# A change to a kernel

A Trainium2 kernel in Tile for eight cores. Each change is traced through the code before it is run; then its result is given, and at the end why.

## The inputs

From the reference program:

~~~python
D_MODEL = 1024
BATCH = 1
SEQ = 512
DEPTH = 1
SSD_HEADS = 16
SSD_HEAD_DIM = 64
SSD_INNER = SSD_HEADS * SSD_HEAD_DIM
SSD_GROUPS = 2
SSD_STATE = 128
SSD_CONV_DIM = SSD_INNER + 2 * SSD_GROUPS * SSD_STATE
CONV_WIDTH = 4
SSD_CHUNK = 128
ATT_HEADS = 8
ATT_KV_HEADS = 2
ATT_HEAD_DIM = 64
ATT_WIDTH = ATT_HEADS * ATT_HEAD_DIM
IDX_HEADS = 4
IDX_HEAD_DIM = 64
TOPK_MAX = 256
Q_BLOCK = 128
POOL_WINDOWS = (2, 4, 8, 16)
POOL_GROUPS = 4
POOL_GROUP_DIM = 128
POOL_WIDTH = POOL_GROUPS * POOL_GROUP_DIM
N_BRANCH = 3
FFN_HIDDEN = ((8 * D_MODEL // 3 + 255) // 256) * 256
EPS = 1e-6
IN_SIZES = (SSD_INNER, SSD_CONV_DIM, SSD_HEADS, ATT_WIDTH, ATT_KV_HEADS * ATT_HEAD_DIM, ATT_KV_HEADS * ATT_HEAD_DIM, IDX_HEADS * IDX_HEAD_DIM, IDX_HEAD_DIM, IDX_HEADS, POOL_WIDTH, N_BRANCH * D_MODEL)
kernel_name = "hybrid_ssd_dsa_pool_gated_block"
_first_inputs = setup_float32
_narrow_inputs = setup_float32
~~~

The reference program's inputs, by name, type and shape, before any split over the cores:

~~~text
x: bfloat16 [1, 512, 1024]
norm1_w: bfloat16 [1, 1024]
w_in: bfloat16 [1, 1024, 7252]
conv_w: bfloat16 [1, 4, 1536]
conv_b: bfloat16 [1, 1536]
dt_bias: bfloat16 [1, 16]
a_log: bfloat16 [1, 16]
d_skip: bfloat16 [1, 16]
ssd_norm_w: bfloat16 [1, 1024]
pool_w: bfloat16 [1, 4, 128, 128]
pool_scale: bfloat16 [1, 512]
w_up_ssd: bfloat16 [1, 1024, 1024]
w_up_attn: bfloat16 [1, 512, 1024]
w_up_pool: bfloat16 [1, 512, 1024]
w_out: bfloat16 [1, 1024, 1024]
norm2_w: bfloat16 [1, 1024]
w_ffn_in: bfloat16 [1, 1024, 5632]
w_ffn_out: bfloat16 [1, 2816, 1024]
final_norm_w: bfloat16 [1024]
~~~

## The kernel

This version passes the check below. Parts that the changes do not touch are left out, as marked.

~~~python
import concourse.bass as bass
import concourse.tile as tile
from concourse import mybir
F32 = mybir.dt.float32
BF = mybir.dt.bfloat16
ALU = mybir.AluOpType
ACTF = mybir.ActivationFunctionType
AX = mybir.AxisListType
ET = mybir.EngineType
D = 1024
T = 512
EPS = 1e-6
NEG = -1e30
Z0, X0, B0, C0, DT0, Q0, K0, V0, QI0, KI0, WI0, U0, G0 = (
    0, 1024, 2048, 2304, 2560, 2576, 3088, 3216, 3344, 3600, 3664, 3668, 4180)
FH = 2816
FS = FH // 8
MT = ((0, 128), (128, 128), (256, 96))
NB = 10
SEGO = (0, 512, 896, 1152)
def input_shard_spec():
    return {}
def kernel(tc, ins, outs):
# ... lines 24 to 27 left out
    out = outs[0][0]
    mm = nc.tensor.matmul
    vec_, act_, pool_ = nc.vector, nc.scalar, nc.gpsimd
    with (
# ... lines 32 to 34 left out
        tc.sbuf_pool(name="act", bufs=1) as act,
        tc.psum_pool(name="ps", bufs=6) as ps,
        tc.psum_pool(name="pt", bufs=2) as pt,
    ):
        def bank(name, dt=F32, n=512):
            return ps.tile([128, n], dt, name=name, tag="mm")
        def v8(p):
            return p[:].rearrange("p (m q) -> p m q", m=8)
        rG = act.tile([128, 8, 3, 64], BF, name="rG")
        rP = act.tile([128, 8, 64], BF, name="rP")
        rA2 = act.tile([128, 8, 64], BF, name="rA2")
        rE1 = act.tile([128, 3, 8, 64], BF, name="rE1")
        rE2 = act.tile([128, 2, 8, 64], BF, name="rE2")
        with tc.collective(replica_groups=groups, shared_outs=[rG[:], rP[:], rA2[:], rE1[:], rE2[:]], sems=6) as cc:
            sG, sP, sA2, sE1, sKV, sE2 = cc.sems
            def r128(v):
                return v.rearrange("(k p) -> k p", p=128)
            def wsl(c0, n):
                return w_in[:, bass.ds(c0, n)].rearrange("(k p) n -> p k n", p=128)
            chain = []
            def ld(o, i, after=None):
                d = nc.sync.dma_start(out=o, in_=i)
                prev = after if after is not None else (chain[-4] if len(chain) >= 4 else None)
                if prev is not None:
                    tc.add_manual_dep(d.ins, prev.ins.name, mybir.DependencyInfo(mybir.DependencyClass.Sync, mybir.DependencyReason.DATA),
                                      reason="queue depth")
                chain.append(d)
            def wld(name, c0, n, parts=2, after=None):
                t = wts.tile([128, 8, n], BF, name=name)
                src = wsl(c0, n)
                q = 8 // parts
                for i in range(parts):
                    ld(t[:, q * i:q * i + q, :], src[:, q * i:q * i + q, :], after)
                return t
            wqi = wts.tile([128, 8, 324], BF, name="wqi")
            xx = act.tile([128, 4, D], BF, name="xx")
            act_.dma_start(out=xx[:, 0, :], in_=x[0:128, :])
            w1r = cst.tile([8, 128], BF, name="w1r")
            act_.dma_start(out=w1r[:], in_=r128(ins["norm1_w"][0]))
            pid_sp = nc.sync.partition_id()
            pid_g = nc.gpsimd.partition_id()
            ug = pid_sp // 2
            x0 = act.tile([67, D], BF, name="x0")
            nc.sync.dma_start(out=x0[3:67, :], in_=x[bass.ds(pid_sp * 64, 64), :])
            nc.sync.dma_start(out=x0[0:3, :], in_=x[bass.ds((pid_sp + 7) % 8 * 64 + 61, 3), :])
            nc.sync.dma_start(out=xx[:, 1, :], in_=x[128:256, :])
            nc.sync.dma_start(out=wqi[:], in_=wsl(QI0, 324))
            for n in (2, 3):
                nc.sync.dma_start(out=xx[:, n, :], in_=x[128 * n:128 * n + 128, :])
            rows = cst.tile([26, 128], BF, name="rows")
            cw, cb = ins["conv_w"][0], ins["conv_b"]
            for t in range(4):
                nc.sync.dma_start(out=rows[4 + 4 * t:8 + 4 * t, :], in_=cw[:, 1024 + 128 * t:1152 + 128 * t])
            nc.sync.dma_start(out=rows[21:25, :], in_=cb[0, 1024:1536].rearrange("(t c) -> t c", t=4))
            nc.sync.dma_start(out=rows[0:4, :], in_=cw[:, bass.ds(pid_sp * 128, 128)])
            nc.sync.dma_start(out=rows[20:21, :], in_=cb[:, bass.ds(pid_sp * 128, 128)])
            nc.sync.dma_start(out=rows[25:26, :], in_=ins["pool_scale"][:, bass.ds(ug * 128, 128)])
            wBC = wts.tile([128, 8, 512], BF, name="wBC")
            bcs = wsl(B0, 512)
            ld(wBC[:, 0:2, :], bcs[:, 0:2, :])
            h2 = cst.tile([128, 6], BF, name="h2")
            for i, nm in enumerate(("dt_bias", "a_log", "d_skip")):
                nc.sync.dma_start(out=h2[:, 2 * i:2 * i + 2], in_=ins[nm][:, bass.ds(pid_sp * 2, 2)].to_broadcast([128, 2]))
            zrow = cst.tile([128, T], BF, name="zrow")
            vec_.memset(zrow[:], 0.0)
            epsc = cst.tile([128, 1], F32, name="epsc")
            vec_.memset(epsc[:], EPS)
            oneb = cst.tile([128, 128], BF, name="oneb")
            vec_.memset(oneb[:], 1.0)
            onem = cst.tile([128, 128], BF, name="onem")
            vec_.memset(onem[:], 1.0 / D)
            def rsqrt(o, i, tmp):
                act_.activation(out=tmp, in_=i, func=ACTF.Sqrt, bias=epsc[:i.shape[0]])
                vec_.reciprocal(out=o, in_=tmp)
            def warm(n):
                p = pt.tile([128, T], F32, name="warm", tag="tr")
                for _ in range(n):
                    mm(p[:], lhsT=oneb[:], rhs=zrow[:], start=True, stop=True)
            one_f = cst.tile([128, 128], F32, name="one_f")
            pool_.memset(one_f[:], 1.0)
            idf = cst.tile([128, 128], F32, name="idf")
            pool_.affine_select(out=idf[:], in_=one_f[:], compare_op=ALU.is_equal, fill=0.0, base=0,
                                pattern=[[-1, 128]], channel_multiplier=1)
            idb = cst.tile([128, 128], BF, name="idb")
            pool_.tensor_copy(out=idb[:], in_=idf[:])
            tb = cst.tile([128, 2], F32, name="tb")
            act_.activation(out=tb[:, 0:1], in_=epsc[:], func=ACTF.Sqrt)
            ftab = cst.tile([67, 8], F32, name="ftab")
            pool_.memset(ftab[:], 1.0)
            pool_.memset(ftab[0:3, 0:1], 0.0)
            flag = cst.tile([67, 1], F32, name="flag")
            pool_.tensor_copy(out=flag[:], in_=ftab[:, bass.ds(pid_g, 1)])
            dup = cst.tile([128, 128], BF, name="dup")
            for a in range(2):
                dv = dup[64 * a:64 * a + 64, :].rearrange("k (b c l) -> k c b l", b=4, c=2)
                for b in range(2):
                    pool_.tensor_copy(out=dv[:, b], in_=idf[64 * a:64 * a + 64, 64 * a:64 * a + 64].rearrange("k (b l) -> k b l", b=4))
            qibd = act.tile([128, 2, 128], BF, name="qibd")
            pool_.memset(qibd[:], 0.0)
            which = cst.tile([1, 128], F32, name="which")
            pool_.iota(which[:].rearrange("p (b c l) -> p b c l", b=4, c=2), pattern=[[0, 4], [1, 2], [0, 16]], base=1, channel_multiplier=0,
                       allow_small_or_imprecise_dtypes=True)
            band = cst.tile([64, 960], BF, name="band")
            pool_.memset(band[:], 0.0)
            pool_.affine_select(out=band[:], in_=band[:], compare_op=ALU.is_ge, fill=NEG, base=448,
                                pattern=[[-1, 960]], channel_multiplier=1)
            pows = cst.tile([128, NB], F32, name="pows")
            for i in range(NB):
                vec_.memset(pows[:, i:i + 1], 1.0625 * 3.0 ** -(i + 1))
            warm(8)
            vps = pt.tile([128, 64], BF, name="vps", tag="tr")
            nc.tensor.transpose(vps[:, 0:8], w1r[:, :], idb[:8, :8])
            w1 = cst.tile([128, 8], F32, name="w1")
            vec_.tensor_copy(out=w1[:], in_=vps[:, 0:8])
            warm(2)
            ssq = act.tile([128, 5, 2], F32, name="ssq")
            rstd = act.tile([128, 5], F32, name="rstd")
            rms = act.tile([128, 5], F32, name="rms")
            def sq_act(src, n, c):
                jk = act.tile([128, D], BF, name="jk", tag="segd", bufs=2)
                act_.activation(out=jk[:src.shape[0], :src.shape[1]], in_=src, func=ACTF.Square, scale=1.0 / 32.0, accum_out=ssq[:src.shape[0], n, c:c + 1])
            def sq_vec(src, n, c):
                jk = act.tile([128, D], BF, name="jk", tag="segd", bufs=2)
                return vec_.scalar_tensor_tensor(out=jk[:src.shape[0], :src.shape[1]], in0=src, scalar=1.0 / D, in1=src,
                                          op0=ALU.mult, op1=ALU.mult, accum_out=ssq[:src.shape[0], n, c:c + 1])
            sq_act(x0[:, 0:512], 4, 0)
            sq_vec(x0[:, 512:], 4, 1)
            vec_.tensor_tensor(out=ssq[:67, 4, 0:1], in0=ssq[:67, 4, 0:1], in1=ssq[:67, 4, 1:2], op=ALU.add)
            act_.activation(out=rms[:67, 4:5], in_=ssq[:67, 4, 0:1], func=ACTF.Sqrt, bias=epsc[:67])
            sq_act(xx[:, 0, :], 0, 0)
            sq_act(xx[:, 1, :], 1, 0)
            xop = pt.tile([128, 8, 68], BF, name="xop", tag="tr")
            for k in range(8):
                nc.tensor.transpose(xop[:, k, 0:67], x0[:, k * 128:(k + 1) * 128], idb[:67, :67])
            xoT = act.tile([128, 8, 64], BF, name="xoT")
            vec_.reciprocal(out=rstd[:67, 4:5], in_=rms[:67, 4:5])
            x0n = act.tile([67, D], BF, name="x0n", tag="L", bufs=2)
            vec_.tensor_scalar(out=x0n[:], in0=x0[:], scalar1=rstd[:67, 4:5], scalar2=flag[:], op0=ALU.mult, op1=ALU.mult)
            vec_.tensor_copy(out=xoT[:], in_=xop[:, :, 3:67])
            xwp = pt.tile([128, 8, 68], BF, name="xwp", tag="tr")
            for k in range(8):
                nc.tensor.transpose(xwp[:, k, 0:67], x0n[:, k * 128:(k + 1) * 128], idb[:67, :67])
            xw = act.tile([128, 8, 68], BF, name="xw")
            for h in range(2):
                sl = slice(4 * h, 4 * h + 4)
                vec_.tensor_tensor(out=xw[:, sl, 0:67], in0=xwp[:, sl, 0:67], in1=w1[:, sl].unsqueeze(2).to_broadcast([128, 4, 67]), op=ALU.mult)
            xo = xw[:, :, 3:67]
            def rst(a):
                sl = slice(2 * a, 2 * a + 2)
                act_.activation(out=rms[:, sl], in_=ssq[:, sl, 0], func=ACTF.Sqrt, bias=epsc[:])
            def scale(a):
                sl = slice(2 * a, 2 * a + 2)
                vec_.reciprocal(out=rstd[:, sl], in_=rms[:, sl])
                for n in (2 * a, 2 * a + 1):
                    vec_.tensor_scalar(out=xx[:, n, :], in0=xx[:, n, :], scalar1=rstd[:, n:n + 1], scalar2=None, op0=ALU.mult)
            rst(0)
            sq_act(xx[:, 2, :], 2, 0)
            sE1t = act.tile([128, 3, 64], BF, name="sE1t")
            e1 = bank("e1")
            for a in range(2):
                for k in range(8):
                    mm(e1[64 * a:64 * a + 64, 0:64], lhsT=wqi[:, k, 256:320], rhs=xo[:, k, :], start=(k == 0), stop=(k == 7))
            e1c = vec_.tensor_copy(out=sE1t[:, 0, :], in_=e1[:, 0:64])
            cc.remote_dma_broadcast_einops(rE1[:, 0], sE1t[:, 0], remote_sem=sE1, repeat="R P F -> S P R F")
            scale(0)
            for i in range(1, 4):
                ld(wBC[:, 2 * i:2 * i + 2, :], bcs[:, 2 * i:2 * i + 2, :], e1c if i == 1 else None)
            cmr = cst.tile([64, 512], BF, name="cmr")
            pool_.tensor_copy(out=cmr[:], in_=band[:, bass.ds(448 - pid_g * 64, 512)])
            qip = bank("qip")
            for i in range(2):
                for k in range(8):
                    mm(qip[:, i * 64:(i + 1) * 64], lhsT=wqi[:, k, i * 128:(i + 1) * 128], rhs=xo[:, k, :], start=(k == 0), stop=(k == 7))
            for a in range(2):
                for k in range(8):
                    mm(qip[64 * a:64 * a + 64, 128:132], lhsT=xo[:, k, :], rhs=wqi[:, k, 320:324], start=(k == 0), stop=(k == 7))
            x3sq = sq_vec(xx[:, 3, :], 3, 0)
            wi = act.tile([128, 2], F32, name="wi")
            vec_.tensor_copy(out=wi[0:64, :], in_=qip[0:64, 128:132:2])
            vec_.tensor_copy(out=wi[64:128, :], in_=qip[64:128, 129:132:2])
            wx = wld("wx", pid_sp * 128 + X0, 128)
            wkv = wts.tile([128, 8, 386], BF, name="wkv")
# ... lines 217 to 221 left out
            rows2 = cst.tile([24, 128], BF, name="rows2")
            for i, nm in enumerate((ins["norm2_w"][0], ins["final_norm_w"], ins["ssd_norm_w"][0])):
                nc.sync.dma_start(out=rows2[8 * i:8 * i + 8, :], in_=r128(nm))
            wq = wts.tile([128, 8, 512], BF, name="wq", tag="wq")
            for h in range(4):
                ld(wq[:, 2 * h:2 * h + 2, :], wsl(Q0, 512)[:, 2 * h:2 * h + 2, :])
            wz = wld("wz", pid_sp * 128 + Z0, 128)
            pw = wts.tile([128, 128], BF, name="pw")
            nc.sync.dma_start(out=pw[:], in_=ins["pool_w"][0].rearrange("g c d -> (g c) d")[bass.ds(ug * 128, 128), :])
            wg = wld("wg", pid_sp * 384 + G0, 384, 4)
            wpa = wts.tile([128, 8, D], BF, name="wpa")
            for h in range(4):
                ld(wpa[:, h, :], ins["w_up_pool"][0][128 * h:128 * h + 128, :])
            for gg in range(2):
                for h in range(2):
                    ld(wpa[64 * gg:64 * gg + 64, 4 + 2 * h:6 + 2 * h, :],
                       ins["w_up_attn"][0][256 * gg + 128 * h:256 * gg + 128 * h + 128, :].rearrange("(i p) n -> p i n", p=64))
            wup, wua = wpa[:, 0:4], wpa[:, 4:8]
            def wfull(name, src):
                t = wts.tile([128, 8, D], BF, name=name)
                for q in range(8):
                    ld(t[:, q, :], src[128 * q:128 * q + 128, :])
                return t
            wus = wfull("wus", ins["w_up_ssd"][0])
            wo = wfull("wo", ins["w_out"][0])
            wfi = wts.tile([128, 8, 2, FS], BF, name="wfi")
            wfo = wts.tile([128, 3, D], BF, name="wfo", tag="wq")
            def ldfi(q, after=None):
                for ab in (1, 0):
                    ld(wfi[:, 4 * q:4 * q + 4, ab, :],
                       ins["w_ffn_in"][0][512 * q:512 * q + 512, bass.ds(pid_sp * FS + ab * FH, FS)].rearrange("(k p) n -> p k n", p=128), after)
            def ldfo():
                for i, (o, n) in enumerate(MT):
                    ld(wfo[:n, i, :], ins["w_ffn_out"][0][bass.ds(pid_sp * FS + o, n), :])
            ldfi(0)
            ldfi(1)
            ldfo()
            wcp = pt.tile([128, 64], F32, name="wcp", tag="tr")
            mm(wcp[:, 0:1], lhsT=which[0:1, :], rhs=one_f[0:1, 0:1], start=True, stop=True)
            wcol = cst.tile([128, 1], F32, name="wcol")
            act_.copy(out=wcol[:], in_=wcp[:, 0:1])
            vps2 = pt.tile([128, 64], BF, name="vps2", tag="tr")
            nc.tensor.transpose(vps2[:, 0:26], rows[:, :], idb[:26, :26])
            vec = cst.tile([128, 26], F32, name="vec")
            act_.copy(out=vec[:], in_=vps2[:, 0:26])
            pad = act.tile([128, T + 3], BF, name="pad")
            pool_.memset(pad[:, 0:3], 0.0)
            diag = act.tile([128, 20, 128], BF, name="diag")
            for i in (1, 2, 3, 4, 0):
                sl = slice(4 * i, 4 * i + 4)
                pool_.tensor_tensor(out=diag[:, sl, :], in0=idb[:].unsqueeze(1).to_broadcast([128, 4, 128]),
                                    in1=vec[:, sl].unsqueeze(2).to_broadcast([128, 4, 128]), op=ALU.mult)
            qv = qip[:, 0:128].rearrange("p (i q) -> p i q", i=2)
            act_.copy(out=qibd[0:64, :, 0:64], in_=qv[0:64])
            act_.copy(out=qibd[64:128, :, 64:128], in_=qv[64:128])
            rst(1)
            act_.activation(out=tb[:, 1:2], in_=epsc[:], func=ACTF.Silu)
            xT = act.tile([128, 8, T], BF, name="xT", tag="R8")
            xtp = [ps.tile([128, 2, T], BF, name="xtp", tag="mm") for _ in range(4)]
            for n in (0, 1):
                for k in range(8):
                    nc.tensor.transpose(xtp[k // 2][:, k % 2, n * 128:(n + 1) * 128], xx[:, n, k * 128:(k + 1) * 128], idb[:])
            scale(1)
            for b in range(4):
                for k in (2 * b, 2 * b + 1):
                    for n in (2, 3):
                        nc.tensor.transpose(xtp[b][:, k % 2, n * 128:(n + 1) * 128], xx[:, n, k * 128:(k + 1) * 128], idb[:])
            def xev(b):
                for k in (2 * b, 2 * b + 1):
                    if b % 2:
                        act_.activation(out=xT[:, k, :], in_=xtp[b][:, k % 2, :], func=ACTF.Copy, scale=w1[:, k:k + 1])
                    else:
                        vec_.tensor_scalar(out=xT[:, k, :], in0=xtp[b][:, k % 2, :], scalar1=w1[:, k:k + 1], scalar2=None, op0=ALU.mult)
            cmp_ = pt.tile([128, T], F32, name="cmp", tag="tr")
            mm(cmp_[:], lhsT=dup[0:64, :], rhs=cmr[:], start=True, stop=True)
            etp = pt.tile([128, 128], BF, name="etp", tag="tr")
            nc.tensor.transpose(etp[:], dup[:], idb[:])
            cmask = cst.tile([128, 512], BF, name="cmask")
            act_.copy(out=cmask[:], in_=cmp_[:])
            et = cst.tile([128, 128], BF, name="et")
            act_.mul(out=et[:], in_=etp[:], mul=0.5)
            xev(0)
            xev(1)
            xev(3)
            cc.wait_inc(sE1, 16, acquire=[rE1[:, 0]])
            kiT = rE1[:, 0].rearrange("p r f -> p (r f)")
            rs = []
            for i in range(2):
                sp = bank("sp")
                mm(sp[:], lhsT=qibd[:, i, :], rhs=kiT, start=True, stop=True)
                r = act.tile([128, T], BF, name=f"relu{i}")
                vec_.tensor_scalar(out=r[:], in0=sp[:], scalar1=0.0, scalar2=wi[:, i:i + 1], op0=ALU.max, op1=ALU.mult)
                rs.append(r)
            xev(2)
            def proj(w, name, n=128):
                p = bank(name)
                for k in range(8):
                    mm(p[:n, :], lhsT=w(k), rhs=xT[:, k, :], start=(k == 0), stop=(k == 7))
                return p
            sE2t = act.tile([128, 8, 2, 64], BF, name="sE2t")
            def bc(t):
                p = bank("bc")
                for k in range(8):
                    mm(p[:, 0:67], lhsT=wBC[:, k, 128 * t:128 * t + 128], rhs=xw[:, k, 0:67], start=(k == 0), stop=(k == 7))
                bp = act.tile([128, 67], BF, name=f"bp{t}")
                act_.copy(out=bp[:], in_=p[:, 0:67])
                return bp
            def bconv(t, bp):
                p = bank("bcv")
                for j in range(4):
                    mm(p[:, 0:64], lhsT=diag[:, 4 + 4 * t + j, :], rhs=bp[:, j:j + 64], start=(j == 0), stop=(j == 3))
                gsl = slice(4 * (t % 2), 4 * (t % 2) + 4)
                act_.activation(out=sE2t[:, gsl, t // 2, :], in_=p[:, 0:64].unsqueeze(1).to_broadcast([128, 4, 64]), func=ACTF.Silu,
                                bias=vec[:, 21 + t:22 + t])
            c0, c1 = bc(0), bc(1)
            scp = bank("scp")
            for i in range(2):
                mm(scp[:], lhsT=dup[:], rhs=rs[i][:], start=(i == 0), stop=(i == 1))
            score = act.tile([128, T], F32, name="score")
            vec_.tensor_tensor(out=score[:], in0=scp[:], in1=cmask[:], op=ALU.add)
            c2, c3 = bc(2), bc(3)
            amask = act.tile([128, T], BF, name="amask")
            def search():
                mnx = act.tile([128, 4], F32, name="mnx")
                vec_.reduce_max(out=mnx[:, 0:1], in_=score[:], axis=AX.X)
                vec_.tensor_reduce(out=mnx[:, 1:2], in_=scp[:], axis=AX.X, op=ALU.min)
                vec_.tensor_tensor(out=mnx[:, 2:3], in0=mnx[:, 0:1], in1=mnx[:, 1:2], op=ALU.subtract)
                yield
                stp = act.tile([128, NB], F32, name="stp")
                off = act.tile([128, NB], F32, name="off")
                vec_.tensor_scalar(out=stp[:], in0=pows[:], scalar1=mnx[:, 2:3], scalar2=None, op0=ALU.mult)
                vec_.tensor_scalar(out=off[:], in0=stp[:], scalar1=wcol[:], scalar2=None, op0=ALU.mult)
                lo = act.tile([128, NB + 1], F32, name="lo")
                up = act.tile([128, NB + 1], F32, name="up")
                own = act.tile([128, NB + 1], F32, name="own")
                md = act.tile([128, NB + 1], F32, name="md")
                cnt = act.tile([128, NB], F32, name="cnt")
                oth = act.tile([128, NB], F32, name="oth")
                vec_.memset(up[:, 0:1], 0.0)
                vec_.scalar_tensor_tensor(out=lo[:, 0:1], in0=stp[:, 0:1], scalar=-3.0, in1=mnx[:, 0:1], op0=ALU.mult, op1=ALU.add)
                vec_.tensor_tensor(out=md[:, 0:1], in0=lo[:, 0:1], in1=off[:, 0:1], op=ALU.add)
                yield
                ge = act.tile([128, T], BF, name="ge")
                for i in range(NB):
                    vec_.scalar_tensor_tensor(out=ge[:], in0=score[:], scalar=up[:, i:i + 1], in1=md[:, i:i + 1].to_broadcast([128, T]),
# ... lines 367 to 382 left out
            def tick(n):
                for _ in range(2 * n):
                    next(se, None)
            tri = cst.tile([128, 512], BF, name="tri")
# ... lines 387 to 389 left out
            neg = cst.tile([128, 128], BF, name="neg")
# ... lines 391 to 394 left out
            xdt = act.tile([128, 2, 4, 128], BF, name="xdt")
            pool_.memset(xdt[:], 0.0)
            qbd = act.tile([128, 4, 128], BF, name="qbd")
            pool_.memset(qbd[:], 0.0)
            dcol = act.tile([128, 1], F32, name="dcol")
            pool_.tensor_copy(out=dcol[0:64, :], in_=h2[0:64, 4:5])
            pool_.tensor_copy(out=dcol[64:128, :], in_=h2[64:128, 5:6])
            wins = cst.tile([128, 4], F32, name="wins")
            for i in range(4):
                pool_.memset(wins[:, i:i + 1], float(2 << i))
            win = cst.tile([128, 1], F32, name="win")
            pool_.tensor_copy(out=win[:], in_=wins[:, bass.ds(pid_g // 2, 1)])
            dif = cst.tile([128, 144], F32, name="dif")
            pool_.iota(dif[:], pattern=[[1, 144]], base=0, channel_multiplier=-1, allow_small_or_imprecise_dtypes=True)
            inw = cst.tile([128, 144], F32, name="inw")
            pool_.tensor_scalar(out=inw[:], in0=dif[:], scalar1=win[:], scalar2=None, op0=ALU.is_lt)
            pool_.affine_select(out=inw[:], in_=inw[:], compare_op=ALU.is_ge, fill=0.0, base=0,
                                pattern=[[1, 144]], channel_multiplier=-1)
            cnts = cst.tile([128, 2], F32, name="cnts")
            pool_.iota(cnts[:, 0:1], pattern=[[0, 1]], base=1, channel_multiplier=1, allow_small_or_imprecise_dtypes=True)
            pool_.tensor_scalar(out=cnts[:, 0:1], in0=cnts[:, 0:1], scalar1=win[:], scalar2=None, op0=ALU.min)
            pool_.tensor_copy(out=cnts[:, 1:2], in_=win[:])
            pbd = cst.tile([128, 2, 144], BF, name="pbd")
            dcn = cst.tile([128, 128], F32, name="dcn")
# ... lines 419 to 422 left out
            ict = cst.tile([128, 17], F32, name="ict")
            pool_.iota(ict[:, 0:16], pattern=[[1, 16]], base=1, channel_multiplier=0, allow_small_or_imprecise_dtypes=True)
            pool_.tensor_scalar(out=ict[:, 0:16], in0=ict[:, 0:16], scalar1=win[:], scalar2=None, op0=ALU.min)
            pool_.tensor_copy(out=ict[:, 16:17], in_=win[:])
            p = proj(lambda k: wx[:, k, :], "xbc")
            act_.copy(out=pad[:, 3:], in_=p[:])
            for t, bp in enumerate((c0, c1, c2, c3)):
                bconv(t, bp)
            for t in range(2):
                cc.remote_dma_broadcast_einops(rE2[:, t], sE2t[:, :, t, :], remote_sem=sE2, rearrange="R P S F -> S P R F")
            us = act.tile([128, 4, 128], BF, name="us")
            dt = act.tile([128, 4, 2], F32, name="dt")
            vps_ = []
            def du(c):
                vp = bank("vp")
                for k in range(8):
                    mm(vp[:, 0:130], lhsT=xT[:, k, c * 128:(c + 1) * 128], rhs=wkv[:, k, 256:386], start=(k == 0), stop=False)
                mm(vp[:, 0:2], lhsT=idb[:], rhs=h2[:, 0:2], start=False, stop=True)
                vps_.append(vp)
            e2 = bank("e2")
            for t in range(2):
                for k in range(8):
                    mm(e2[:, 64 * t:64 * t + 64], lhsT=wkv[:, k, 128 * t:128 * t + 128], rhs=xo[:, k, :], start=(k == 0), stop=(k == 7))
            act_.copy(out=sE1t[:, 1:3, :], in_=e2[:, 0:128].rearrange("p (t q) -> p t q", t=2))
            for t in (1, 2):
                cc.remote_dma_broadcast_einops(rE1[:, t], sE1t[:, t], remote_sem=sKV, repeat="R P F -> S P R F")
            p = bank("cv")
            for j in range(4):
                mm(p[:], lhsT=diag[:, j, :], rhs=pad[:, j:j + T], start=(j == 0), stop=(j == 3))
            xs = act.tile([128, T], BF, name="xs")
            act_.activation(out=xs[:], in_=p[:], func=ACTF.Silu, bias=vec[:, 20:21])
# ... lines 454 to 458 left out
            ea = act.tile([128, 2], F32, name="ea")
            act_.activation(out=ea[:], in_=h2[:, 2:4], func=ACTF.Exp)
            ah = act.tile([128, 4, 2], BF, name="ah")
            for j in range(2):
                act_.activation(out=ah[:, :, j], in_=dt[:, :, j], func=ACTF.Copy, scale=ea[:, j:j + 1])
            for c in range(4):
                act_.copy(out=us[:, c, :], in_=vps_[c][:, 2:130])
            tp = pt.tile([128, T], BF, name="tpx", tag="tr")
            for c in range(4):
                nc.tensor.transpose(tp[:, c * 128:(c + 1) * 128], xs[:, c * 128:(c + 1) * 128], idb[:])
            vps3 = pt.tile([128, 64], BF, name="vps3", tag="tr")
            nc.tensor.transpose(vps3[:, 0:24], rows2[:, :], idb[:24, :24])
            vec2 = cst.tile([128, 24], F32, name="vec2")
            act_.copy(out=vec2[:], in_=vps3[:, 0:24])
            w2h = act.tile([128, 8], F32, name="w2h")
            pool_.tensor_scalar(out=w2h[:], in0=vec2[:, 0:8], scalar1=0.5, scalar2=None, op0=ALU.mult)
            id2 = cst.tile([128, 128], BF, name="id2")
# ... lines 476 to 481 left out
            for a in range(2):
                for b in range(2):
                    act_.mul(out=qbd[64 * a:64 * a + 64, b:4:2, 64 * a:64 * a + 64],
                             in_=qp[64 * b:64 * b + 64, 128 * a:128 * a + 128].rearrange("p (i q) -> p i q", i=2), mul=0.125)
            acp = bank("acp")
            acv = acp[:, 0:8].rearrange("p (c j) -> p c j", c=4)
            mm(acv, lhsT=tri[:, 0:128], rhs=ah[:], start=True, stop=False)
            for c in range(3):
                mm(acv[:, c + 1:4, :], lhsT=oneb[:], rhs=ah[:, c:c + 1, :].to_broadcast([128, 3 - c, 2]), start=False, stop=False)
            mm(acp[:, 8:16], lhsT=tri[:, 0:128], rhs=ah[:].rearrange("p c j -> p (c j)"), start=False, stop=True)
            nac = act.tile([128, 16], F32, name="nac")
            act_.copy(out=nac[:], in_=acp[:, 0:16])
            nacs, nacl = [nac[:, 8 * i:8 * i + 8].rearrange("p (c j) -> p c j", c=4) for i in range(2)]
            abs_, segs, Ls = [], [], []
            def seg(j):
                ab = bank("ab")
                for c in range(4):
                    mm(ab[:, 128 * c:], lhsT=ah[:, c, j:j + 1].to_broadcast([128, 128]), rhs=tri[:, :T - 128 * c], start=(c == 0), stop=(c == 3))
                abs_.append(ab)
                ad = bank("ad")
                for c in range(4):
                    mm(ad[:, 128 * c:128 * c + 128], lhsT=ah[:, c, j:j + 1].to_broadcast([128, 128]), rhs=tri[:, 0:128], start=(c == 0), stop=False)
                mm(ad[:].rearrange("p (b l) -> p b l", b=4), lhsT=idb[:], rhs=neg[:].unsqueeze(1).to_broadcast([128, 4, 128]), start=False, stop=True)
                segs.append(ad[:].rearrange("p (b l) -> p b l", b=4))
            def decay(j):
                ab, segd = abs_[j], segs[j]
                L = act.tile([128, 1280], BF, name="L", tag="L", bufs=2)
                for b in range(3):
                    o, n = SEGO[b], T - 128 * b
                    act_.activation(out=L[:, o + 128:o + n], in_=ab[:, 128 * b + 128:], func=ACTF.Exp, scale=-1.0, bias=nacs[:, b, j:j + 1])
                for b in range(4):
                    o = SEGO[b]
                    act_.activation(out=L[:, o:o + 128], in_=segd[:, b, :], func=ACTF.Exp, scale=-1.0, bias=nacl[:, b, j:j + 1])
                Ls.append(L)
# ... lines 516 to 524 left out
            BT, CT = [rE2[:, t].rearrange("p r f -> p (r f)") for t in range(2)]
            cbt = act.tile([128, 1280], BF, name="cbt")
            cbps = []
            def cb_(bs):
                p = pt.tile([128, T], F32, name="cbp", tag="tr")
                o, w = 0, []
                for b in bs:
                    n = T - 128 * b
                    mm(p[:, o:o + n], lhsT=BT[:, b * 128:(b + 1) * 128], rhs=CT[:, b * 128:], start=True, stop=True)
                    w.append((cbt[:, SEGO[b]:SEGO[b] + n], p[:, o:o + n]))
                    o += n
                for d, s in w:
                    act_.copy(out=d, in_=s)
            cb_((0,))
            cb_((1, 3))
            decay(1)
            xsT = act.tile([128, T], BF, name="xsT")
            act_.copy(out=xsT[:], in_=tp[:])
            tpv = xsT[:].rearrange("p (c j d) -> p c j d", c=4, j=2)
            for j in range(2):
# ... lines 545 to 548 left out
            sGt = act.tile([128, 8, 3, 64], BF, name="sGt")
            def gatep(b):
                return proj(lambda k: wg[:, k, 128 * b:128 * b + 128], "gp")
            def gatee(b, p):
                act_.activation(out=sGt[:, :, b, :], in_=p[:].rearrange("p (s f) -> p s f", s=8), func=ACTF.Tanh, scale=0.5)
            gp0 = gatep(0)
            tick(5)
            icr = cst.tile([128, 17], F32, name="icr")
            vec_.reciprocal(out=icr[:], in_=ict[:])
            plb = act.tile([128, T], BF, name="plb")
            act_.activation(out=plb[:, 16:], in_=pp[:, 16:], func=ACTF.Copy, scale=icr[:, 16:17])
            th = act.tile([128, T], BF, name="th")
# ... lines 561 to 563 left out
            sz = act.tile([128, T], BF, name="sz")
# ... lines 565 to 567 left out
            att = act.tile([128, 8, T], BF, name="att", tag="xx")
# ... lines 569 to 572 left out
            for i in range(4):
                lp = bank("lp")
                mm(lp[:], lhsT=qbd[:, i, :], rhs=kT, start=True, stop=False)
                mm(lp[:], lhsT=et[:], rhs=amask[:], start=False, stop=True)
                lps.append(lp)
            vtp = pt.tile([128, T], BF, name="vtp", tag="tr")
            for c in range(4):
                nc.tensor.transpose(vtp[:, c * 128:(c + 1) * 128], rE1[:, 2, 2 * c:2 * c + 2].rearrange("p r f -> p (r f)"), idb[:])
            v2 = act.tile([128, 4, 128], BF, name="v2")
            act_.copy(out=v2[:], in_=vtp[:].rearrange("p (c d) -> p c d", c=4))
            yp = bank("yp")
            for j in range(2):
# ... lines 585 to 588 left out
            for i in range(4):
                mx = act.tile([128, 4], F32, name=f"mx{i}")
                vec_.reduce_max(out=mx[:, 0:1], in_=lps[i][:], axis=AX.X, negate=True)
                pr = att[:, i]
                act_.activation(out=pr, in_=lps[i][:], func=ACTF.Exp, bias=mx[:, 0:1], accum_out=mx[:, 1:2])
                mxs.append(mx)
                prs.append(pr)
            sPt = act.tile([128, 8, 64], BF, name="sPt")
            mp = bank("mp")
            mm(mp[:], lhsT=pw[:], rhs=plb[:], start=True, stop=True)
            act_.activation(out=sPt[:], in_=mp[:].rearrange("p (s f) -> p s f", s=8), func=ACTF.Copy, scale=vec[:, 25:26])
            cc.remote_dma_broadcast_einops(rP[:], sPt[:], remote_sem=sP, rearrange="R P S F -> S P R F")
            def prob(i):
                vec_.reciprocal(out=mxs[i][:, 2:3], in_=mxs[i][:, 1:2])
                pn = act.tile([128, T], BF, name=f"pn{i}", tag="pn", bufs=2)
                vec_.tensor_scalar(out=pn[:], in0=prs[i], scalar1=mxs[i][:, 2:3], scalar2=None, op0=ALU.mult)
                tp = pt.tile([128, T], BF, name="tpp", tag="tr")
                for c in range(4):
                    nc.tensor.transpose(tp[:, c * 128:(c + 1) * 128], pn[:, c * 128:(c + 1) * 128], idb[:])
                return tp[:].rearrange("p (c q) -> p c q", c=4)
            gp1 = gatep(1)
# ... lines 610 to 612 left out
            y1 = act.tile([128, T], F32, name="y1")
            vec_.scalar_tensor_tensor(out=y1[:], in0=xs[:], scalar=dcol[:], in1=yp[:], op0=ALU.mult, op1=ALU.add)
            sA2t = act.tile([128, 8, 64], BF, name="sA2t")
            vec_.scalar_tensor_tensor(out=sA2t[:].rearrange("p s f -> p (s f)"), in0=y1[:], scalar=0.5, in1=sz[:], op0=ALU.mult, op1=ALU.mult)
            cc.remote_dma_broadcast_einops(rA2[:], sA2t[:], remote_sem=sA2, rearrange="R P S F -> S P R F")
            gp2 = gatep(2)
            act_.copy(out=pT[:, :, 0, :], in_=tvs[0])
            act_.copy(out=pT[:, :, 1, :], in_=tvs[1])
            gatee(2, gp2)
            cc.remote_dma_broadcast_einops(rG[:].rearrange("p r t f -> p r (t f)"), sGt[:].rearrange("p r t f -> p r (t f)"),
# ... lines 623 to 633 left out
            ya = act.tile([128, 4, 64], BF, name="ya")
            ops = []
            def pv(i):
                op = bank("op")
                for c in range(4):
                    mm(op[:, 0:128], lhsT=v2[:, c, :], rhs=pT[:, c, i, :], start=(c == 0), stop=(c == 3))
                ops.append(op)
            def bq(r):
                return r[:].unsqueeze(1).to_broadcast([128, 8, 64])
            def bm(c0):
                return vec2[:, c0:c0 + 8].unsqueeze(2).to_broadcast([128, 8, 64])
            cc.wait_inc(sA2, 16, acquire=[rA2[:]])
            yw = act.tile([128, 8, 64], BF, name="yw")
            nsq = act.tile([128, 8, 64], BF, name="nsq", tag="sq")
# ... lines 648 to 651 left out
            for i in range(4):
                f = (act_.copy, vec_.tensor_copy)[i % 2]
                f(out=ya[0:64, i, :], in_=ops[i][0:64, 0:64])
                f(out=ya[64:128, i, :], in_=ops[i][64:128, 64:128])
# ... lines 656 to 658 left out
            ry = act.tile([128, 64], F32, name="ry")
            nya = act.tile([128, 64], F32, name="nya")
# ... lines 661 to 663 left out
            m1 = act.tile([128, 8, 64], F32, name="m1")
            m2 = act.tile([128, 8, 64], F32, name="m2", tag="segd", bufs=2)
            m3 = act.tile([128, 8, 64], F32, name="m3")
            g0 = act.tile([128, 8, 64], F32, name="g0", tag="score")
            mg = act.tile([128, 8, 64], BF, name="mg")
# ... lines 669 to 687 left out
            for q in range(2):
                hp = bank("hp")
                hv.append(hp[:, 0:256].rearrange("p (m q) -> p m q", m=4))
                mm(hp[:, 0:256], lhsT=id2[:], rhs=xoT[:, 4 * q:4 * q + 4, :].rearrange("p m q -> p (m q)"), start=True, stop=False)
            hT = act.tile([128, 8, 64], F32, name="hT")
            hw = act.tile([128, 8, 64], BF, name="hw")
        rHt = wts.tile([128, 2, 8, 4, 64], BF, name="rHt", tag="wBC")
        rH = [rHt[:, q] for q in range(2)]
        rR = act.tile([128, 8, 64], F32, name="rR", tag="y1")
        rC = [wts.tile([128, 8, 4, 64], BF, name=f"rC{i}", tag=("wg", "wkv")[i]) for i in range(2)]
        rOb = wts.tile([128, 8, 1024], BF, name="rOb", tag="wpa")
        rO = [rOb[0:64, 4 * q:4 * q + 4].rearrange("p a (b c) -> p (a b) c", b=2) for q in range(2)]
        with tc.collective(replica_groups=groups, shared_outs=[rH[0], rH[1], rR[:], rC[0][:], rC[1][:], rO[0], rO[1]], sems=7) as cc:
# ... lines 701 to 711 left out
            n2q = act.tile([128, 8, 64], BF, name="n2q", tag="sq")
# ... lines 713 to 718 left out
            r2 = act.tile([128, 64], F32, name="r2")
            n2a = act.tile([128, 64], F32, name="n2a")
            rsqrt(r2[:], n2p[:, 0:64], n2a[:])
            cc.remote_dma_broadcast_einops(rR[:], r2[:], remote_sem=sR, repeat="R P F -> S P R F")
            for q in range(2):
                sl = slice(4 * q, 4 * q + 4)
                vec_.tensor_scalar(out=hT[:, sl], in0=hv[q], scalar1=0.5, scalar2=None, op0=ALU.mult)
            warm(6)
            act_.activation(out=tb[:, 1:2], in_=epsc[:], func=ACTF.Silu)
            rRf = rR[:].rearrange("p r f -> p (r f)")
# ... lines 729 to 738 left out
            for i, (o, n) in enumerate(MT):
                bns.append(act.tile([128, T], BF, name=f"bn{i}", tag=f"bn{i}"))
                ans.append(act.tile([128, T], F32, name="an", tag="segd", bufs=2))
                sls.append(act.tile([128, T], BF, name=f"sl{i}", tag="pn", bufs=2))
                acts.append(act.tile([128, T], BF, name=f"ac{i}", tag=f"relu{i}" if i < 2 else "ge"))
            def evb(i):
                o, n = MT[i]
                vec_.tensor_tensor(out=bns[i][:n, :], in0=fb[2 * i + 1][:n, :], in1=rRf[:n, :], op=ALU.mult)
            def eva(i):
                o, n = MT[i]
                vec_.tensor_tensor(out=ans[i][:n, :], in0=fb[2 * i][:n, :], in1=rRf[:n, :], op=ALU.mult)
                act_.activation(out=sls[i][:n, :], in_=ans[i][:n, :], func=ACTF.Silu)
            def prod(i):
                n = MT[i][1]
                vec_.tensor_tensor(out=acts[i][:n, :], in0=sls[i][:n, :], in1=bns[i][:n, :], op=ALU.mult)
# ... lines 754 to 762 left out
            sCb = act.tile([128, 2, 8, 4, 64], BF, name="sCb", tag="R8")
            for q in range(2):
# ... lines 765 to 771 left out
                for m in range(4):
# ... lines 773 to 775 left out
                    else:
                        act_.copy(out=sCt[:, :, m, :], in_=pv)
                cc.remote_dma_broadcast_einops(rC[q][:].rearrange("p r k f -> p r (k f)"), sCt.rearrange("p r k f -> p r (k f)"),
                                               remote_sem=(sC0, sC1)[q], rearrange="R P S F -> S P R F")
            act_.activation(out=tb[:, 1:2], in_=epsc[:], func=ACTF.Sqrt)
            h3 = act.tile([128, 8, 64], F32, name="h3", tag="m1")
            h3w = act.tile([128, 8, 64], BF, name="h3w")
            sq3 = act.tile([128, 8, 64], BF, name="sq3", tag="sq")
            s3p = bank("s3p")
            op = pt.tile([64, D], BF, name="opt", tag="tr")
            for q in range(2):
                cc.wait_inc((sC0, sC1)[q], 16, acquire=[rC[q][:]])
                fp = bank("fp")
                for r in range(8):
                    mm(fp[:, 0:256], lhsT=idb[:], rhs=rC[q][:, r].rearrange("p k f -> p (k f)"), start=(r == 0), stop=(r == 7))
                sl8 = slice(4 * q, 4 * q + 4)
                vec_.tensor_tensor(out=h3[:, sl8, :], in0=fp[:, 0:256].rearrange("p (k f) -> p k f", k=4), in1=hT[:, sl8, :], op=ALU.add)
                act_.activation(out=sq3[:, sl8, :], in_=h3[:, sl8, :], func=ACTF.Square)
                vec_.tensor_tensor(out=h3w[:, sl8, :], in0=h3[:, sl8, :], in1=bm(8)[:, sl8, :], op=ALU.mult)
                if q == 0:
                    warm(6)
                for k in range(4 * q, 4 * q + 4):
                    mm(s3p[:64, 0:1], lhsT=sq3[:, k, :], rhs=onem[:, 0:1], start=(k == 0), stop=(k == 7))
                for m in range(4 * q, 4 * q + 4):
                    nc.tensor.transpose(op[:, m * 128:(m + 1) * 128], h3w[:, m, :], idb[:])
            r3 = act.tile([64, 2], F32, name="r3")
            rsqrt(r3[:, 1:2], s3p[:64, 0:1], r3[:, 0:1])
            sOt = act.tile([64, D], BF, name="sOt")
# ... lines 804 to 808 left out
            for q in range(2):
                cc.wait_inc((sO0, sO1)[q], 16, acquire=[rO[q]])
                nc.sync.dma_start(out=ov[:, :, q, :], in_=rO[q])
~~~

## The check

Each version is built for the chip and then run in the instruction-level simulator with its race detector on. The run must end, and the outputs must be finite and agree with the reference within bounds. A version can fail by a data race, a semaphore race, a deadlock, NaN or inf, wrong values, a read of memory that it has not written, or a refusal by the build. The simulator fills memory that was never written with NaN and refuses most reads of bytes that still belong to an earlier tile. Tile gives a tile its slot at its first write; tiles of one tag take their slots in the order in which the code first writes them, while other ready work may be reordered; a deadlock over slots is found when the kernel is built. The race detector takes semaphore waits and drains, with what follows from them, as order. Queue order serves between TensorE's matmuls and transposes, except in the row-tile case below; on another engine it does not order a compute instruction's write after an earlier compute instruction's read, whatever the distance. It also counts as data races, when nothing orders them, two engines on one PSUM bank and 32-partition quadrant, reads included; two matmuls from different row tiles of one tiling mode into one bank and quadrant; and two Pool instructions in which different Q7 cores both read or both write the same 16 partitions, the cores being counted from each operand's start partition. A wait on an engine's compute instruction covers its earlier compute instructions. Most reads of SBUF or PSUM bytes last written under another tensor's name are refused, padding included.

## Change 1, to the kernel above

~~~diff
--- before.py
+++ after.py
@@ -83,8 +83,7 @@
                 nc.sync.dma_start(out=xx[:, n, :], in_=x[128 * n:128 * n + 128, :])
             rows = cst.tile([26, 128], BF, name="rows")
             cw, cb = ins["conv_w"][0], ins["conv_b"]
-            for t in range(4):
-                nc.sync.dma_start(out=rows[4 + 4 * t:8 + 4 * t, :], in_=cw[:, 1024 + 128 * t:1152 + 128 * t])
+            nc.sync.dma_start(out=rows[4:20, :].rearrange("(j t) c -> j t c", j=4), in_=cw[:, 1024:1536].rearrange("j (t c) -> j t c", t=4))
             nc.sync.dma_start(out=rows[21:25, :], in_=cb[0, 1024:1536].rearrange("(t c) -> t c", t=4))
             nc.sync.dma_start(out=rows[0:4, :], in_=cw[:, bass.ds(pid_sp * 128, 128)])
             nc.sync.dma_start(out=rows[20:21, :], in_=cb[:, bass.ds(pid_sp * 128, 128)])
@@ -141,12 +140,7 @@
             pows = cst.tile([128, NB], F32, name="pows")
             for i in range(NB):
                 vec_.memset(pows[:, i:i + 1], 1.0625 * 3.0 ** -(i + 1))
-            warm(8)
-            vps = pt.tile([128, 64], BF, name="vps", tag="tr")
-            nc.tensor.transpose(vps[:, 0:8], w1r[:, :], idb[:8, :8])
-            w1 = cst.tile([128, 8], F32, name="w1")
-            vec_.tensor_copy(out=w1[:], in_=vps[:, 0:8])
-            warm(2)
+            warm(6)
             ssq = act.tile([128, 5, 2], F32, name="ssq")
             rstd = act.tile([128, 5], F32, name="rstd")
             rms = act.tile([128, 5], F32, name="rms")
@@ -166,10 +160,14 @@
             xop = pt.tile([128, 8, 68], BF, name="xop", tag="tr")
             for k in range(8):
                 nc.tensor.transpose(xop[:, k, 0:67], x0[:, k * 128:(k + 1) * 128], idb[:67, :67])
+            vps = pt.tile([128, 64], BF, name="vps", tag="tr")
+            nc.tensor.transpose(vps[:, 0:8], w1r[:, :], idb[:8, :8])
+            w1 = cst.tile([128, 8], F32, name="w1")
             xoT = act.tile([128, 8, 64], BF, name="xoT")
             vec_.reciprocal(out=rstd[:67, 4:5], in_=rms[:67, 4:5])
             x0n = act.tile([67, D], BF, name="x0n", tag="L", bufs=2)
             vec_.tensor_scalar(out=x0n[:], in0=x0[:], scalar1=rstd[:67, 4:5], scalar2=flag[:], op0=ALU.mult, op1=ALU.mult)
+            vec_.tensor_copy(out=w1[:], in_=vps[:, 0:8])
             vec_.tensor_copy(out=xoT[:], in_=xop[:, :, 3:67])
             xwp = pt.tile([128, 8, 68], BF, name="xwp", tag="tr")
             for k in range(8):
@@ -256,6 +254,11 @@
             ldfi(0)
             ldfi(1)
             ldfo()
+            xT = act.tile([128, 8, T], BF, name="xT", tag="R8")
+            xtp = [ps.tile([128, 2, T], BF, name="xtp", tag="mm") for _ in range(4)]
+            for n in (0, 1):
+                for k in range(8):
+                    nc.tensor.transpose(xtp[k // 2][:, k % 2, n * 128:(n + 1) * 128], xx[:, n, k * 128:(k + 1) * 128], idb[:])
             wcp = pt.tile([128, 64], F32, name="wcp", tag="tr")
             mm(wcp[:, 0:1], lhsT=which[0:1, :], rhs=one_f[0:1, 0:1], start=True, stop=True)
             wcol = cst.tile([128, 1], F32, name="wcol")
@@ -276,12 +279,15 @@
             act_.copy(out=qibd[64:128, :, 64:128], in_=qv[64:128])
             rst(1)
             act_.activation(out=tb[:, 1:2], in_=epsc[:], func=ACTF.Silu)
-            xT = act.tile([128, 8, T], BF, name="xT", tag="R8")
-            xtp = [ps.tile([128, 2, T], BF, name="xtp", tag="mm") for _ in range(4)]
-            for n in (0, 1):
-                for k in range(8):
-                    nc.tensor.transpose(xtp[k // 2][:, k % 2, n * 128:(n + 1) * 128], xx[:, n, k * 128:(k + 1) * 128], idb[:])
             scale(1)
+            cmp_ = pt.tile([128, T], F32, name="cmp", tag="tr")
+            mm(cmp_[:], lhsT=dup[0:64, :], rhs=cmr[:], start=True, stop=True)
+            etp = pt.tile([128, 128], BF, name="etp", tag="tr")
+            nc.tensor.transpose(etp[:], dup[:], idb[:])
+            cmask = cst.tile([128, 512], BF, name="cmask")
+            act_.copy(out=cmask[:], in_=cmp_[:])
+            et = cst.tile([128, 128], BF, name="et")
+            act_.mul(out=et[:], in_=etp[:], mul=0.5)
             for b in range(4):
                 for k in (2 * b, 2 * b + 1):
                     for n in (2, 3):
@@ -292,14 +298,6 @@
                         act_.activation(out=xT[:, k, :], in_=xtp[b][:, k % 2, :], func=ACTF.Copy, scale=w1[:, k:k + 1])
                     else:
                         vec_.tensor_scalar(out=xT[:, k, :], in0=xtp[b][:, k % 2, :], scalar1=w1[:, k:k + 1], scalar2=None, op0=ALU.mult)
-            cmp_ = pt.tile([128, T], F32, name="cmp", tag="tr")
-            mm(cmp_[:], lhsT=dup[0:64, :], rhs=cmr[:], start=True, stop=True)
-            etp = pt.tile([128, 128], BF, name="etp", tag="tr")
-            nc.tensor.transpose(etp[:], dup[:], idb[:])
-            cmask = cst.tile([128, 512], BF, name="cmask")
-            act_.copy(out=cmask[:], in_=cmp_[:])
-            et = cst.tile([128, 128], BF, name="et")
-            act_.mul(out=et[:], in_=etp[:], mul=0.5)
             xev(0)
             xev(1)
             xev(3)
@@ -329,7 +327,7 @@
             def bconv(t, bp):
                 p = bank("bcv")
                 for j in range(4):
-                    mm(p[:, 0:64], lhsT=diag[:, 4 + 4 * t + j, :], rhs=bp[:, j:j + 64], start=(j == 0), stop=(j == 3))
+                    mm(p[:, 0:64], lhsT=diag[:, 4 + 4 * j + t, :], rhs=bp[:, j:j + 64], start=(j == 0), stop=(j == 3))
                 gsl = slice(4 * (t % 2), 4 * (t % 2) + 4)
                 act_.activation(out=sE2t[:, gsl, t // 2, :], in_=p[:, 0:64].unsqueeze(1).to_broadcast([128, 4, 64]), func=ACTF.Silu,
                                 bias=vec[:, 21 + t:22 + t])
~~~

### Trace

1. The hunks in order.
 - Conv weights: four DMAs into `rows[4:20]` become one; the row order goes from 4+4t+j to 4+4j+t.
 - The early `vps`/`w1` block leaves, and `warm(8)`, `warm(2)` become `warm(6)` (PSUM tag "tr").
 - `vps` and the `w1` copy reappear after the `xop` transposes.
 - `xT`, the `xtp` tiles (tag "mm") and their n=0,1 transposes move ahead of `wcp`.
 - `cmp_`, `etp`, `cmask`, `et` move ahead of the n=2,3 transposes.
 - `bconv` reads `diag[:, 4 + 4 * j + t, :]`.

2. Does the index pair agree? The DMA puts `cw[j, 1024+128t+c]` in row 4+4j+t. For t=0, j=0 that is row 4; for t=2, j=1 row 10; for t=3, j=3 row 19. Every row 4..19 is named once. The transpose makes them columns of `vec`, and `diag[:, s]` is `idb` scaled by `vec[:, s]`. `bconv(2)` at j=1 takes 4+4+2=10; `bconv(3)` at j=3 takes 19. The own taps 0..3, and biases 20 and 21..24, are not moved. Values match.

3. Is the new destination addressed correctly? `rows[4:20, :].rearrange("(j t) c -> j t c", j=4)` gives steps of 4 rows, 1 row, 1 element. The t dim steps whole partitions behind the leading dim. The Trainium skill (DMA: Bandwidth & Descriptors) warns that a non-leading dim of that sort builds and runs but takes the partition from dim 0 only. Carried literally, t=1..3 would run past the 256-byte row in partitions 4, 8, 12, 16, leaving 5..7 and others unwritten under the transpose of `rows`.

4. Is it carried literally? The two outer dims are nested: 4 rows × 4 and 1 row × 4 are exactly 16 consecutive rows, one partition dim of 16. Each side of a DMA can be split differently, as the same page's account of k from both sides' slowest dims implies. Source as [4, 512] and destination as [16, 128] would hold the same 2048 elements in the same order. The printed lines do not show whether the builder folds them. This is an open risk, not a demonstrated fault.

5. Slots of "tr", two of them. First writes: warm s0, `xop` s1, `vps` s0 after warm, `xwp` s0 after `vps`, `wcp` s1 after `xop`, `vps2` s0 after `xwp`. `xop` is released by the `xoT` copy, `vps` by the `w1` copy; both Vector instructions precede anything on that queue that needs `xwp`. `xwp` is released by the `xw` multiplies, which read `w1`, already written. No cycle.

6. Next, `cmp_` needs `wcp` gone (the `wcol` copy), `etp` needs `vps2` gone (the `vec` copy). Both Scalar copies stand earlier than `cmask`. The n=2,3 transposes wait for `scale(1)`, which needs `rst(1)`, itself before `cmask` on that queue. `cmp_` operands `dup` and `cmr` are written earlier by Pool. Order is acyclic.

7. Slots of "mm", six: `e1`, `qip`, four `xtp`, total six in both orders. The moved n=0,1 transposes need no release of `qip`, whose `qibd` copies now follow them. `sp` then takes the slot of `e1`, whose reader `e1c` is long past. The halves of each `xtp` bank are read only by `xev`, after n=2,3 on TensorE. A transpose in 2-byte form overwrites only its 128 even-aligned columns and clears bits without touching data, so the earlier halves stay.

8. Inputs of the moved transposes: `xx[:, 0:2]` were scaled by `scale(0)` earlier. `xT` is first written in `xev`, so its tag "R8" slot timing is unchanged.

9. The removed block carried no explicit wait. `w1` is first read in the `xw` product, after the new copy. `vps[:, 0:8]` is fully written for 128 partitions from `w1r` of 8 rows. `warm` writes only, with no reader, so fewer trips alter nothing.

10. Weighing: slots, indices and ordering close. The riskiest new access is the destination of the merged DMA; its consecutive rows 4..19 make it one partition dim of 16 if folded. Literal lowering would leave rows unwritten and stop at the `vps2` transpose. The forecast is a pass, with that reservation.

Verdict before the run: it passes the check (chance of passing: 62 in 100).

### Result

The version read memory that it had not written, or went out of bounds.

~~~text
concourse.bass_interp.WorkerFailure: Worker process crashed during simulation: 1 (exit code 1), 2 (exit code 1), 3 (exit code 1), 4 (exit code 1), 5 (exit code 1), 6 (exit code 1), 7 (exit code 1), 8 (exit code 1)
Worker 1 raised ValueError: rows_135: access pattern [[512, 4], [1, 512]] at element offset 512, with 2-byte elements, spans bytes [0, 1024) of each partition, counted from the tensor's first byte there, but the tensor's bytes there are [0, 256). On trn2 a run past the end does not wrap into the next partition: it lands on whatever is allocated after the tensor in the same one. Keep the access inside the tensor, or allocate one tensor that covers the whole range
(The other workers' errors are in this exception's `raised`, and on stderr.)
~~~

## Trying a fix

Step 3 found this fault, and step 4 left it open. A row of `rows` is 128 elements, so offset 512 is row 4 and step 512 is j's four rows. The t step of 128 joined c into `[1, 512]`: 1024 bytes against 256. One row block per j repairs this in the new order.

~~~diff
--- before.py
+++ after.py
@@ -84,5 +84,6 @@
             rows = cst.tile([26, 128], BF, name="rows")
             cw, cb = ins["conv_w"][0], ins["conv_b"]
-            nc.sync.dma_start(out=rows[4:20, :].rearrange("(j t) c -> j t c", j=4), in_=cw[:, 1024:1536].rearrange("j (t c) -> j t c", t=4))
+            for j in range(4):
+                nc.sync.dma_start(out=rows[4 + 4 * j:8 + 4 * j, :], in_=cw[j, 1024:1536].rearrange("(t c) -> t c", t=4))
             nc.sync.dma_start(out=rows[21:25, :], in_=cb[0, 1024:1536].rearrange("(t c) -> t c", t=4))
             nc.sync.dma_start(out=rows[0:4, :], in_=cw[:, bass.ds(pid_sp * 128, 128)])
~~~

Each destination is now four consecutive partitions of 128 elements, the same form as the passing `cb` load into `rows[21:25, :]`. The four blocks fill rows 4 to 19 once, with tap j of block t in row 4+4j+t, as `bconv` expects. The DMA count returns to that of the passing kernel, and no memory is added. What remains is a fault hidden behind this one in the moved PSUM tiles; steps 5 to 7 find no cycle there, so a pass is likely. Chance of passing: 88 in 100.

The patched version passed the check.

The pass confirms that four row blocks, one per j, fill `rows` as `bconv` reads it, and the check found no second fault; the patched version was not run on a chip. The patch cures the fault and adds no order. It gives up the merging of four loads into one, and keeps the new row order and the PSUM moves, none of which a run tested alone.

## Why change 1 failed

The rule that decides the case is in the message and in the Trainium skill's DMA: Bandwidth & Descriptors page: the partition comes from dim 0 only, and later steps run on in the same partition. A chip would be harmed: 768 bytes per addressed partition land on whatever lies behind `rows`, and twelve of its rows stay unloaded. That follows from the skill page. Before the change, dim 0 of each destination stepped one row.

The trace in hindsight. Step 4 went wrong. Step 3 had the rule and the right rows, then step 4 supposed that "The two outer dims are nested" and might be folded into one partition dim of 16. Nothing printed folds them. That k is chosen from both sides' slowest dims says nothing of a fold across partitions. The page's own example, an SBUF tensor viewed as `(k p) f -> p k f`, with its "builds and runs but mis-addresses", should have decided it.

Step 3's "others unwritten under the transpose of `rows`" names a later effect; the access itself is refused. Step 10 puts the stop at the `vps2` transpose, which is false: the run stops at the DMA's own access. Step 2's "The DMA puts `cw[j, 1024+128t+c]` in row 4+4j+t" is false of the merged DMA, which would reach only rows 4, 8, 12 and 16 with their first 128 elements; it holds for the patch. The index pairing of step 2 and the absence of a cycle in steps 5 to 7 agree with the pass of the patched version, which keeps those edits.

To carry over. When several SBUF-side DMAs are merged into one by a `rearrange` that splits the partition dim, write out step and count per dim: any dim behind the first whose step is a whole row runs past the row in the same partition, and a hoped-for fold is no defence.
